# A change to a kernel

A Trainium2 kernel in Tile. Each change is traced through the code before it is run; then its result is given, and at the end why.

## The inputs

From the reference program:

~~~python
D_MODEL = 2048
BATCH = 1
SEQ = 512
DEPTH = 1
HEAD_DIM = 128
CONV_WIDTH = D_MODEL // 2
CONV_GROUPS = CONV_WIDTH // HEAD_DIM
DIL_PAIRS = ((128, 1), (512, 4), (2048, 16))
N_DIL = len(DIL_PAIRS)
HEADS_PER_DIL = (D_MODEL // 2) // HEAD_DIM
N_PAT_HEADS = N_DIL * HEADS_PER_DIL
ATTN_OUT_WIDTH = HEADS_PER_DIL * HEAD_DIM
MIX_WIDTH = CONV_WIDTH + ATTN_OUT_WIDTH
QKV_WIDTH = N_PAT_HEADS * HEAD_DIM
PROJ_WIDTH = 3 * CONV_WIDTH + 3 * QKV_WIDTH
SPLITS = [CONV_WIDTH, 2 * CONV_WIDTH, 3 * CONV_WIDTH,
          3 * CONV_WIDTH + QKV_WIDTH, 3 * CONV_WIDTH + 2 * QKV_WIDTH]
D_FF = 256 * (-(-(8 * D_MODEL) // (3 * 256)))
N_BUCKETS = 32
MAX_DISTANCE = 2048
BLK = 128
LN_EPS = 1e-5
ALPHA = (2 * DEPTH) ** 0.25
BETA = (8 * DEPTH) ** -0.25
kernel_name = "hybrid_conv_dilated_attn_deepnorm_layer"
_drawn_inputs = setup_inputs
def setup_inputs(seed: int = 0) -> dict:
    key = jax.random.key(seed)
    ks = jax.random.split(key, 13)
    f32 = jnp.float32
    col_scale = jnp.concatenate([
        jnp.full((CONV_WIDTH,), BETA, f32),
        jnp.ones((2 * CONV_WIDTH + 2 * QKV_WIDTH,), f32),
        jnp.full((QKV_WIDTH,), BETA, f32)])
    return {
        "x": jax.random.normal(ks[0], (BATCH, SEQ, D_MODEL), f32),
        "w_in": jax.random.normal(ks[1], (DEPTH, D_MODEL, PROJ_WIDTH), f32) * (D_MODEL ** -0.5) * col_scale,
        "conv_mix_w": jax.random.normal(ks[2], (DEPTH, 3, CONV_WIDTH), f32) * (3 ** -0.5),
        "w_out": jax.random.normal(ks[3], (DEPTH, MIX_WIDTH, D_MODEL), f32) * (MIX_WIDTH ** -0.5) * BETA,
        "ln1_g": 1.0 + 0.02 * jax.random.normal(ks[4], (DEPTH, D_MODEL), f32),
        "ln1_b": 0.02 * jax.random.normal(ks[5], (DEPTH, D_MODEL), f32),
        "w_up": jax.random.normal(ks[6], (DEPTH, D_MODEL, 2 * D_FF), f32) * (D_MODEL ** -0.5) * BETA,
        "ffn_conv_w": jax.random.normal(ks[7], (DEPTH, 3, 2 * D_FF), f32) * (3 ** -0.5),
        "ffn_conv_b": 0.02 * jax.random.normal(ks[8], (DEPTH, 2 * D_FF), f32),
        "w_down": jax.random.normal(ks[9], (DEPTH, D_FF, D_MODEL), f32) * (D_FF ** -0.5) * BETA,
        "ln2_g": 1.0 + 0.02 * jax.random.normal(ks[10], (DEPTH, D_MODEL), f32),
        "ln2_b": 0.02 * jax.random.normal(ks[11], (DEPTH, D_MODEL), f32),
        "rel_bias": 0.2 * jax.random.normal(ks[12], (N_BUCKETS, N_PAT_HEADS), f32),
    }
def setup_inputs(seed=0):
    import zlib
    import numpy as np
    out = dict(_drawn_inputs(seed))
    spreads = {}
    factors = {'ln1_g': 7.775,
     'ln1_b': 7.433,
     'ffn_conv_b': 8.0,
     'ln2_g': 8.202,
     'ln2_b': 8.328,
     'rel_bias': 8.0}
    for name, (base, spread) in spreads.items():
        noise = np.random.default_rng([zlib.crc32(name.encode()), seed]).standard_normal(out[name].shape)
        drawn = base * np.exp(spread * noise) if base else spread * noise
        out[name] = __import__('jax').numpy.asarray(drawn.astype(out[name].dtype))
    for name, factor in factors.items():
        out[name] = (out[name] * factor).astype(out[name].dtype)
    return out
~~~

## The kernel

This version passes the check below.

~~~python
import functools
import math
from contextlib import ExitStack
import numpy as np
import concourse.bass as bass
import concourse.tile as tile
from concourse import mybir
from concourse.masks import make_identity
from concourse._compat import with_exitstack
F32 = mybir.dt.float32
F32R = mybir.dt.float32r
AF = mybir.ActivationFunctionType
OP = mybir.AluOpType
AX = mybir.AxisListType
P = 128
D = 2048
S = 512
KT = D // P
NH = 8
NCONV = 8
DFF = 5632
FT = DFF // P
ALPHA = 2.0 ** 0.25
EPS = 1e-5
QSCALE = P ** -0.5
NEG = -3.0e38
BLK = 2048
LA, LB = 383, 255
LTOT = LA + 2 * LB
def _pairs():
    out = []
    for j in range(0, NCONV, 2):
        out += [("u", j, 0), ("c", j, 0), ("b", j, 0)]
    for h in range(0, NH, 2):
        for g in range(3):
            out += [("q", h, g), ("k", h, g), ("v", h, g)]
    return out
def _tile_col(kind, a, g):
    if kind in "ubc":
        return {"u": 0, "b": 8, "c": 16}[kind] + a
    return 24 + {"q": 0, "k": 24, "v": 48}[kind] + g * NH + a
PAIRS = _pairs()
NP1 = len(PAIRS)
UNIT = 1024
NWARM = 6
XS, XL, XF, XR = 4, (0, 0, 1, 4), (1, 2, 3, 6), (7, 9, 11, 12)
HF, HR = 3, (6, 8, 10, 12)
RING = 4
RAWS = 3
PRE1, PRE3 = (1, 5), (1, 5)
PROD = {1: ("A11", "B11", "x1"), 5: ("S1", "T1", "x3"), 6: ("S2", "T2", "x1"), 3: ("S4", "B22", "x3"),
        7: ("S3", "T3", "x1"), 4: ("A22", "T4", "x4"), 2: ("A12", "B21", "x2"),
        "a": ("A11", "B11", "x2"), "b": ("A12", "B21", "x2"), "c": ("A11", "B12", "x3"), "d": ("A12", "B22", "x3"),
        "e": ("S3", "B11", "x4"), "g": ("A22", "B21", "x4"), "f": ("S3", "B12", "x1"), "h": ("A22", "B22", "x1")}
SNAP = {1: ("m", 0), 5: ("m", 1), 7: ("n", 0), 6: ("n", 1)}
MAIN = [1, 5, 6, 3, 7, 4, 2]
LAST = [1, 5, 2, 6, 3, 7, 4]
PLAIN = ["bg", "dh", "e", "f"]
def _plain(seq):
    return isinstance(seq[0], str)
def _banks(q):
    return {"m" if PROD[i][2] in ("x1", "x2") else "n" for i in (q if isinstance(q, str) else [q])}
class Chunks:
    def __init__(self, tiles, j):
        self.tiles, self.j = tiles, j
    def __getitem__(self, at):
        k = at[1]
        if isinstance(k, slice):
            return self.tiles[k.start // 2][:, self.j]
        return self.tiles[k // 2][:, self.j, k % 2]
@with_exitstack
def layer_kernel(ctx: ExitStack, tc: tile.TileContext, xT, x, w_in, w_out, w_up, w_down, cw, fw, lnp, lnc, table,
                 onehot, mask, out):
    nc = tc.nc
    ctx.enter_context(tc.manual_schedule())
    mm = nc.tensor.matmul
    const = ctx.enter_context(tc.tile_pool(name="const", bufs=1))
    wpool = ctx.enter_context(tc.tile_pool(name="wpool", bufs=RING))
    psum = ctx.enter_context(tc.tile_pool(name="psum", bufs=1, space=bass.MemoryType.PSUM))
    dram = ctx.enter_context(tc.tile_pool(name="dram", bufs=1, space=bass.MemoryType.DRAM))
    uid = [0]
    def nm(s):
        uid[0] += 1
        return f"{s}_{uid[0]}"
    def mkpool(stack, name, side="left"):
        return stack.enter_context(tc.tile_pool(name=name, bufs=1, reuse_waits="tile", side=side))
    def bank(i):
        return psum.tile([P, 512], F32, tag=f"bk{i}", name=nm(f"bk{i}"))
    free_banks = list(range(8))
    def get_bank():
        i = free_banks.pop(0)
        return i, bank(i)
    qkv_d = dram.tile([NH, P, 9, S], F32, name="qkv_d")
    yc_d = dram.tile([P, NCONV, S], F32, name="yc_d")
    part_d = dram.tile([4, P, 4, 512], F32, name="part_d")
    n_d = dram.tile([4, P, D], F32, name="n_d")
    act_d = dram.tile([P, FT, S], F32, name="act_d")
    seq_d = dram.tile([3, NH, P, 384], F32, name="seq_d")
    stA_d = dram.tile([NH, S, 2], F32, name="stA_d")
    stB_d = dram.tile([NH, S, 2], F32, name="stB_d")
    ident = const.tile([P, P], F32, name="ident")
    cw_t = const.tile([P, NCONV, 3], F32, name="cw_t")
    fw_t = const.tile([P, 2 * FT, 4], F32, name="fw_t")
    gb_t = const.tile([P, KT, 2], F32, name="gb_t")
    raws, ops, extra = [], [], {}
    st = {"load": 0, "front": 0, "back": 0, "used": 0, "ringed": 0, "freed": 0}
    class Raw:
        def __init__(self, src, cols):
            self.src, self.cols, self.left, self.tile = src, cols, 0, None
            raws.append(self)
    def load_ok():
        n = st["load"]
        return n < len(raws) and (n < RAWS or raws[n - RAWS].left == 0)
    def load_next():
        r = raws[st["load"]]
        r.tile = wpool.tile([P, 2 * UNIT], F32, tag="raw", name=nm("raw"), bufs=RAWS)
        nc.sync.dma_start(r.tile[:, :r.cols], r.src)
        st["load"] += 1
    def tt_tile():
        return wpool.tile([P, UNIT], F32, tag="tt", name=nm("tt"), bufs=3)
    class Op:
        def __init__(self, kind, parts, box=None, ext=0):
            self.kind, self.parts, self.box, self.ext = kind, parts, box, ext
            for r, _ in parts:
                r.left += 1
            ops.append(self)
        def view(self, i):
            r, o = self.parts[i]
            while r.tile is None:
                assert load_ok()
                load_next()
            return r.tile[:, o:o + UNIT]
        def front(self):
            v = [self.view(i) for i in range(len(self.parts))]
            if self.kind[0] == "T":
                self.src = tt_tile()
                prev = v[1] if len(v) > 1 else self.box["T1" if self.kind == "T2" else "T2"]
                nc.vector.tensor_sub(self.src, v[0], prev)
                self.box[self.kind] = self.src
            else:
                self.src = v[0]
            if self.ext:
                self.hi = extra[self.ext].tile([P, UNIT], F32R, name=nm("ehi"))
                self.lo = extra[self.ext].tile([P, UNIT], F32R, name=nm("elo"))
            else:
                self.hi = wpool.tile([P, UNIT], F32R, tag="whi", name=nm("whi"), bufs=RING)
                self.lo = wpool.tile([P, UNIT], F32R, tag="wlo", name=nm("wlo"), bufs=RING)
            nc.scalar.activation(self.hi, self.src, AF.Copy)
        def back(self):
            nc.vector.tensor_sub(self.lo, self.src, self.hi.bitcast(F32))
            for r, _ in self.parts:
                r.left -= 1
    def back_upto(n):
        while st["back"] < n:
            ops[st["back"]].back()
            st["back"] += 1
    def pump(upto=None):
        while upto is None or st["front"] < upto:
            while load_ok():
                load_next()
            i = st["front"]
            if i >= len(ops):
                return
            op = ops[i]
            if (op.ext not in extra) if op.ext else (st["ringed"] - st["freed"] >= RING):
                return
            op.front()
            st["front"] += 1
            if not op.ext:
                st["ringed"] += 1
            back_upto(st["front"] - 1)
    def take():
        i = st["used"]
        if st["front"] <= i:
            pump()
        assert st["front"] > i
        back_upto(i + 1)
        st["used"] += 1
        return ops[i]
    def free(op):
        if not op.ext:
            st["freed"] += 1
        pump()
    def wino_ops(src, p, seq):
        if set(seq) <= {1, 2}:
            for q in seq:
                Op("B", [(Raw(src[p, q - 1][:, :UNIT], UNIT), 0)])
            return
        if _plain(seq):
            rows = {}
            for q in seq:
                i, j = int(PROD[q[0]][1][1]) - 1, int(PROD[q[0]][1][2]) - 1
                if i not in rows:
                    rows[i] = Raw(src[p, i], 2 * UNIT)
                Op("B", [(rows[i], j * UNIT)])
            return
        ra, rb = Raw(src[p, 0], 2 * UNIT), Raw(src[p, 1], 2 * UNIT)
        b11, b12, b21, b22 = (ra, 0), (ra, UNIT), (rb, 0), (rb, UNIT)
        parts = {"B11": [b11], "B21": [b21], "B22": [b22], "T1": [b12, b11], "T2": [b22], "T3": [b12, b22],
                 "T4": [b21]}
        box = {}
        for q in seq:
            k = PROD[q][1]
            Op(k, parts[k], box)
    def tm_ops(src, ext=0):
        r = Raw(src, 2 * UNIT)
        for i in range(2):
            Op("W", [(r, i * UNIT)], None, ext)
    def plan(n, nplain, npre):
        pl, wi = range(nplain), range(nplain, nplain + npre)
        seqs = [(p, [1], True) for p in wi] + [(p, ["a", "c"], True) for p in pl] + [(p, [2], True) for p in wi]
        seqs += [(p, PLAIN, False) for p in pl]
        for p in range(nplain, n):
            seqs.append((p, [q for q in (LAST if p == n - 1 else MAIN) if p >= nplain + npre or q > 2], False))
        return seqs
    plan1, plan3 = plan(NP1, *PRE1), plan(FT, *PRE3)
    for p, seq, _ in plan1:
        wino_ops(w_in, p, seq)
    for c in range(4):
        tm_ops(w_out[0, c])
        tm_ops(w_out[1, c])
    for c in range(4):
        tm_ops(w_out[2, c])
    for c in range(4):
        tm_ops(w_out[3, c], 1 if c < 2 else 0)
    for p, seq, _ in plan3:
        wino_ops(w_up, p, seq)
    NQ = FT // 4
    for q in range(NQ):
        for c in range(4):
            tm_ops(w_down[q, c], 2 if q == NQ - 1 and c < 2 else 0)
    def split(hi, lo, src):
        nc.scalar.activation(hi, src, AF.Copy)
        nc.vector.tensor_sub(lo, src, hi.bitcast(F32))
    pending = []
    def later(n, fn):
        pending.append([n, fn])
    def tick(n=1):
        for e in pending:
            e[0] -= n
        due = [e for e in pending if e[0] <= 0]
        pending[:] = [e for e in pending if e[0] > 0]
        for e in due:
            e[1]()
    def flush():
        while pending:
            tick(100)
    pairb = {}
    def region(p, name):
        rg = pairb.setdefault(p, {})
        b = "m" if name in ("x1", "x2") else "n"
        if b not in rg:
            rg[b + "i"], rg[b] = get_bank()
        return rg[b][:, 256:] if name in ("x1", "x3") else rg[b][:, :256]
    def product(p, q, X, last):
        op = take()
        for q in q if isinstance(q, str) else [q]:
            xn, _, reg = PROD[q]
            xh, xl = X[xn]
            first = not _banks(q) & set(pairb.get(p, {}))
            ps = region(p, reg)
            for k in range(8):
                w = slice(k * P, (k + 1) * P)
                mm(ps, op.hi[:, w], xh[:, k], start=first and k == 0, stop=False, skip_group_check=True)
                mm(ps, op.hi[:, w], xl[:, k], start=False, stop=False, skip_group_check=True)
                mm(ps, op.lo[:, w], xh[:, k], start=False, stop=last and k == 7, skip_group_check=True)
        return op
    kept = {}
    def run_pre(pl, X, keep, hook):
        pre = [(p, q) for p, seq, early in pl if early for q in seq]
        for i, (p, q) in enumerate(pre):
            free(product(p, q, X, False))
            if i == len(pre) - 4:
                for r in sorted({p for p, q in pre if q == "a"}):
                    kept[r] = keep()
                    for j, reg in enumerate(("x2", "x3")):
                        nc.scalar.activation(kept[r][:, j], region(r, reg), AF.Copy)
            hook()
    def run_plain(pl, X, otile, done, hook):
        def finish(p):
            o = otile()
            for i, reg in ((0, "x2"), (2, "x3")):
                nc.scalar.activation(o[:, i], region(p, reg), AF.Copy)
            for i, j, reg in ((1, 0, "x4"), (3, 1, "x1")):
                nc.vector.tensor_add(o[:, i], region(p, reg), kept[p][:, j])
            free_banks.extend((pairb[p]["ni"], pairb[p]["mi"]))
            del pairb[p]
            done(p, o)
        for p, seq, pre in pl:
            if pre or not _plain(seq):
                continue
            for i, q in enumerate(seq):
                op = product(p, q, X, not _banks(q) & set().union(*map(_banks, seq[i + 1:])))
                if i == len(seq) - 1:
                    later(2, functools.partial(finish, p))
                free(op)
                tick()
                hook()
    def run_pairs(pl, X, stile, otile, bands, done, hook=None):
        for p, seq, pre in pl:
            if pre or _plain(seq):
                continue
            sn = {b: stile(b).rearrange("p (a t) -> p a t", a=2) for b in "mn"}
            def snap(q):
                b, i = SNAP[q]
                nc.scalar.activation(sn[b][:, i], region(p, PROD[q][2]), AF.Copy)
            if 1 not in seq:
                snap(1)
            box = {"todo": 2}
            def combine(p, b, sn, box):
                if "o" not in box:
                    box["o"] = otile()
                bands(p, box["o"], b, pairb[p][b], sn[b])
                free_banks.append(pairb[p][b + "i"])
                box["todo"] -= 1
                if box["todo"] == 0:
                    del pairb[p]
                    done(p, box["o"])
            sent = set()
            for i, q in enumerate(seq):
                left = set(seq[i + 1:])
                op = product(p, q, X, not _banks(q) & set().union(*map(_banks, left)))
                if q in SNAP:
                    snap(q)
                for b, need in (("m", {7, 2, 5}), ("n", {3, 4, 6, 7})):
                    if b not in sent and not need & left:
                        sent.add(b)
                        later(2, functools.partial(combine, p, b, sn, box))
                free(op)
                tick()
                if hook:
                    hook(p, q)
    def schedule(at):
        n = [0]
        def hook():
            for fn in at.get(n[0], []):
                fn()
            n[0] += 1
        return hook
    def tm_unit(banks, Y, k0, ts, first, last, op):
        for i in range(2):
            yh, yl = Y[k0 + i]
            w = slice(i * 512, (i + 1) * 512)
            for n, t in enumerate(ts):
                tt = slice(t * P, (t + 1) * P)
                mm(banks[n], yh[:, tt], op.hi[:, w], start=first and i == 0, stop=False)
                mm(banks[n], yh[:, tt], op.lo[:, w], start=False, stop=False)
                mm(banks[n], yl[:, tt], op.hi[:, w], start=False, stop=last and i == 1)
    def tm_use(banks, Y, k0, first, last):
        op = take()
        tm_unit(banks, Y, k0, range(4), first, last, op)
        free(op)
    def put(X, name, ks, src):
        nc.scalar.activation(X[name][0][:, ks], src, AF.Copy)
    def low(X, name, ks, src):
        nc.vector.tensor_sub(X[name][1][:, ks], src, X[name][0][:, ks].bitcast(F32))
    def s_raw(pool, n):
        return [pool.tile([P, 2, 2, 256], F32, tag=f"{n}_{i}", name=nm(n)) for i in range(4)]
    def s_alloc(X, pools):
        for n in ("S2", "S4"):
            tiles = [None] * 4
            X[n] = (Chunks(tiles, 0), Chunks(tiles, 1))
        X["pools"] = pools
    def s_first(X, raw, k):
        ks = slice(k, k + 2)
        a11, a21, a22 = raw["S2"][k // 2][:, 0], raw["S4"][k // 2][:, 0], raw["S4"][k // 2][:, 1]
        s3 = tt_tile().rearrange("p (s t) -> p s t", t=256)[:, :2]
        put(X, "A22", ks, a22)
        nc.vector.tensor_sub(s3, a21, a11)
        put(X, "S3", ks, s3)
        low(X, "A22", ks, a22)
        low(X, "S3", ks, s3)
    def s_rest(X, raw, k):
        ks = slice(k, k + 2)
        (a11, a12), (a21, a22) = ([raw[n][k // 2][:, j] for j in range(2)] for n in ("S2", "S4"))
        v = tt_tile().rearrange("p (s t) -> p s t", t=256)
        w = tt_tile().rearrange("p (s t) -> p s t", t=256)
        s1, s2, s4 = v[:, :2], v[:, 2:], w[:, :2]
        nc.vector.tensor_add(s1, a21, a22)
        put(X, "S1", ks, s1)
        nc.vector.tensor_sub(s2, s1, a11)
        nc.vector.tensor_sub(s4, a12, s2)
        for n in ("S2", "S4"):
            X[n][0].tiles[k // 2] = X["pools"][n].tile([P, 2, 2, 256], F32R, tag=f"{n}_{k // 2}", name=nm(n))
        put(X, "S2", ks, s2)
        put(X, "S4", ks, s4)
        low(X, "S1", ks, s1)
        low(X, "S2", ks, s2)
        low(X, "S4", ks, s4)
    def xtile(pool, n):
        return tuple(pool.tile([P, 8, 256], F32R, tag=n + s, name=nm(n + s)) for s in "hl")
    ph1 = ExitStack()
    xp = mkpool(ph1, "xp")
    X = {n: xtile(xp, n) for n in ("A11", "A12", "S1")}
    raw = {n: s_raw(xp, n) for n in ("S2", "S4")}
    X.update((n, xtile(xp, n)) for n in ("S3", "A22"))
    s_alloc(X, {"S2": xp, "S4": xp})
    tps = ExitStack()
    tp = mkpool(tps, "tp1", "right")
    def x_load(i, k):
        nc.sync.dma_start(raw["S2"][k // 2][:, i], xT[:, i, k:k + 2])
    def x_split(i, k):
        n = ("A11", "A12")[i]
        split(X[n][0][:, k:k + 2], X[n][1][:, k:k + 2], raw["S2"][k // 2][:, i])
    wt = tt_tile()[:, :256 + P]
    nc.vector.memset(wt, 0.0)
    nc.scalar.activation(ident[:, 0:1], wt[:, 0:1], AF.Copy)
    i, b = get_bank()
    for _ in range(NWARM):
        mm(b[:, :256], wt[:, :P], wt[:, P:], start=True, stop=True)
    free_banks.insert(0, i)
    def x2_load(i):
        nc.sync.dma_start(raw["S4"][i], xT[:, 2:4, 2 * i:2 * i + 2])
    x_load(0, 0)
    load_next()
    for k in range(2, 8, 2):
        x_load(0, k)
    load_next()
    load_next()
    x2_load(0)
    x_split(0, 0)
    pump(1)
    back_upto(1)
    for k in range(2, 8, 2):
        x_split(0, k)
    pump()
    todo = {}
    def plan_work(i, fn, *args):
        todo.setdefault(i, []).append(functools.partial(fn, *args))
    for i in range(1, 4):
        plan_work(XL[i], x2_load, i)
    for i in range(4):
        plan_work(2 + i // 2, x_load, 1, 2 * i)
        plan_work(XS + i // 2, x_split, 1, 2 * i)
        plan_work(XF[i], s_first, X, raw, 2 * i)
        plan_work(XR[i], s_rest, X, raw, 2 * i)
    hook = schedule(todo)
    def keep1():
        return tp.tile([P, 2, 256], F32, tag="kp", name=nm("kp"), bufs=PRE1[0])
    run_pre(plan1, X, keep1, hook)
    make_identity(nc, ident)
    nc.sync.dma_start(cw_t, cw)
    nc.sync.dma_start(fw_t, fw)
    nc.sync.dma_start(gb_t, lnc)
    def stile1(b):
        return tp.tile([P, 512], F32, tag="s" + b, name=nm("s" + b), bufs=2)
    def otile1():
        return tp.tile([P, 4, 256], F32, tag="o", name=nm("o"), bufs=3)
    def bias_setup(g=0):
        if g == 0:
            held["tb"] = tp.tile([32, 3 * NH], F32, name="tb")
            nc.gpsimd.dma_start(held["tb"], table)
        a, b = [0, LA, LA + LB, LTOT][g:g + 2]
        v = otile1().rearrange("p a b -> p (a b)")
        oh, mk = v[:32, 0:b - a], v[:NH, 512:512 + b - a]
        nc.sync.dma_start(oh, onehot[:, a:b])
        nc.sync.dma_start(mk, mask[:, a:b])
        def finish():
            i, ps = get_bank()
            mm(ps[:NH, :b - a], held["tb"][:, g * NH:(g + 1) * NH], oh, start=True, stop=True)
            nc.vector.tensor_add(mk, ps[:NH, :b - a], mk)
            free_banks.append(i)
            nc.gpsimd.dma_start(seq_d[g, :, :, :b - a], mk[:, None].to_broadcast([NH, P, b - a]))
            if g < 2:
                later(2, lambda: bias_setup(g + 1))
        later(5, finish)
    def bands(p, o, b, ps, sn):
        dst = o[:, 0::3] if b == "m" else o[:, 1:3]
        nc.vector.tensor_add(dst, ps.rearrange("p (a t) -> p a t", a=2), sn)
    def bands1(p, o, b, ps, sn):
        if PAIRS[p][2] == 0:
            return bands(p, o, b, ps, sn)
        ov = o.rearrange("p a t -> p (a t)").rearrange("p (f r m) -> p f r m", f=2, r=4)
        for i in range(2):
            f, h = (i, i) if b == "m" else (i, 1 - i)
            nc.vector.tensor_add(ov[:, f, :, 64 * h:64 * h + 64],
                                 ps[:, 256 * i:256 * i + 256].rearrange("p (m r) -> p r m", r=4),
                                 sn[:, i].rearrange("p (m r) -> p r m", r=4))
    held = {}
    def taps(dst, src, w):
        for sh in (1, 2):
            nc.vector.scalar_tensor_tensor(dst[:, sh:], src[:, :S - sh], w[:, 2 - sh:3 - sh], dst[:, sh:],
                                           op0=OP.mult, op1=OP.add)
    def done1(p, o):
        kind, a, g = PAIRS[p]
        o = o.rearrange("p (f h) t -> p f (h t)", f=2)
        if kind == "u":
            held["u"] = o
        elif kind == "c":
            nc.vector.tensor_mul(o, o, held["u"])
            cc = held["u"]
            for f in range(2):
                nc.scalar.activation(cc[:, f], o[:, f], AF.Copy, scale=cw_t[:, a + f, 2:3])
                later(1 + f, functools.partial(taps, cc[:, f], o[:, f], cw_t[:, a + f]))
            held["c"] = cc
        elif kind == "b":
            nc.vector.tensor_mul(o, o, held["c"])
            nc.gpsimd.dma_start(yc_d[:, a:a + 2], o)
            if a == NCONV - 2:
                bias_setup()
        else:
            slot = 6 + g if kind == "v" else 2 * g + (kind == "k")
            nc.gpsimd.dma_start(qkv_d[a:a + 2, :, slot, :].rearrange("h p t -> p h t"), o)
    run_plain(plan1, X, otile1, done1, hook)
    run_pairs(plan1, X, stile1, otile1, bands1, done1)
    ph1.close()
    ybs, yas, ycs, ats = ExitStack(), ExitStack(), ExitStack(), ExitStack()
    at = mkpool(ats, "at")
    H = {}
    def a_load(h, eng):
        d = H[h] = {}
        d["qk"] = at.tile([P, 6, S], F32, tag="qk", name=nm("qk"), bufs=2)
        d["ba"] = at.tile([P, 384], F32, tag="ba", name=nm("ba"))
        d["bb"] = at.tile([P, 256], F32, tag="bb", name=nm("bb"))
        eng.dma_start(d["qk"], qkv_d[h, :, 0:6, :])
        def toep(g, off, n):
            s = seq_d[g, h]
            return bass.AP(tensor=s.tensor, offset=s.offset + off, ap=[[383, P], [1, n]])
        eng.dma_start(d["ba"][:, 0:P], toep(0, 255, P))
        eng.dma_start(d["ba"][:, P:], toep(0, 127, 256))
        eng.dma_start(d["bb"][:, :P], toep(1, 127, P))
        eng.dma_start(d["bb"][:, P:], toep(2, 127, P))
    def a_loadv(h, eng):
        H[h]["v"] = at.tile([P, 3, S], F32, tag="v", name=nm("v"))
        eng.dma_start(H[h]["v"], qkv_d[h, :, 6:9, :])
    def yc_load(q):
        r = at.tile([P, 4, S], F32, tag="pt", name=nm("ycr"))
        (nc.sync if q else nc.gpsimd).dma_start(r, yc_d[:, 4 * q:4 * q + 4])
        return r
    a_load(0, nc.gpsimd)
    ycr = [yc_load(0)]
    flush()
    tps.close()
    yap = mkpool(yas, "yap", "right")
    ya = [yap.tile([P, 2, S], F32R, tag=f"S2_{i}", name=nm("ya")) for i in range(4)]
    ybp = mkpool(ybs, "ybp", "right")
    yb = ybp.tile([P, 2, 4, S], F32R, name="yb")
    ycp = mkpool(ycs, "ycp", "right")
    yc = [ycp.tile([P, 4, S], F32R, name=nm("yc")) for _ in range(4)]
    Y = []
    for hi, lo in ((yc[0], yc[1]), (yc[2], yc[3])):
        Y += [(hi[:, i], lo[:, i]) for i in range(4)]
    Y += [(ya[i][:, 0], ya[i][:, 1]) for i in range(4)] + [(yb[:, 0, i], yb[:, 1, i]) for i in range(4)]
    def a_scores(h):
        d = H[h]
        qk, ba, bb = d["qk"], d["ba"], d["bb"]
        SA = d["SA"] = at.tile([P, 4, 256], F32, tag="SA", name=nm("SA"), bufs=2)
        SB = d["SB"] = at.tile([P, 4, 256], F32, tag="SB", name=nm("SB"), bufs=2)
        sx = d["st"] = at.tile([P, 2, 8, 2], F32, tag="st", name=nm("st"), bufs=2)
        for pr in range(2):
            ps = bank(4 + pr)
            for i in range(2):
                n = 2 * pr + i
                lo = 0 if n else P
                mm(ps[:, i * 256 + lo:(i + 1) * 256], qk[:, 0, n * P:(n + 1) * P],
                   qk[:, 1, (n - 1) * P + lo:(n + 1) * P], start=True, stop=True)
            if pr == 0:
                nc.vector.scalar_tensor_tensor(SA[:, 0:2].rearrange("p a b -> p (a b)")[:, P:], ps[:, P:], QSCALE,
                                               ba, op0=OP.mult, op1=OP.add)
            else:
                nc.vector.scalar_tensor_tensor(
                    SA[:, 2:4], ps.rearrange("p (a b) -> p a b", a=2), QSCALE,
                    ba[:, None, P:].to_broadcast([P, 2, 256]), op0=OP.mult, op1=OP.add)
        for pr in range(2):
            ps = bank(6 + pr)
            for i in range(2):
                r = 2 * pr + i
                rs = slice(r * P, (r + 1) * P)
                for g in range(2):
                    o = i * 256 + g * P
                    mm(ps[:, o:o + P], qk[:, 2 + 2 * g, rs], qk[:, 3 + 2 * g, rs], start=True, stop=True)
            nc.vector.scalar_tensor_tensor(
                SB[:, 2 * pr:2 * pr + 2], ps.rearrange("p (a b) -> p a b", a=2), QSCALE,
                bb[:, None, :].to_broadcast([P, 2, 256]), op0=OP.mult, op1=OP.add)
        nc.vector.tensor_reduce(sx[:, 0, 0:1, 0], SA[:, 0, P:], axis=AX.X, op=OP.max, negate=True)
        nc.vector.tensor_reduce(sx[:, 0, 1:4, 0], SA[:, 1:], axis=AX.X, op=OP.max, negate=True)
        nc.vector.tensor_reduce(sx[:, 0, 4:8, 0], SB, axis=AX.X, op=OP.max, negate=True)
        for n in range(4):
            lo = 0 if n else P
            nc.scalar.activation(SA[:, n, lo:], SA[:, n, lo:], AF.Exp, bias=sx[:, 0, n, 0:1],
                                 accum_out=sx[:, 0, n, 1:2])
        for n in range(4):
            nc.scalar.activation(SB[:, n], SB[:, n], AF.Exp, bias=sx[:, 0, 4 + n, 0:1],
                                 accum_out=sx[:, 0, 4 + n, 1:2])
        with nc.allow_non_contiguous_dma(reason="softmax statistics"):
            nc.gpsimd.dma_start(stA_d[h].rearrange("(n i) s -> i n s", n=4), sx[:, 0, 0:4, :])
            nc.gpsimd.dma_start(stB_d[h].rearrange("(m r) s -> m r s", r=4), sx[:, 0, 4:8, :])
            nc.gpsimd.dma_start(sx[:, 1, 0:4, :], stB_d[h].rearrange("(n i) s -> i n s", n=4))
            nc.gpsimd.dma_start(sx[:, 1, 4:8, :], stA_d[h].rearrange("(m r) s -> m r s", r=4))
    def a_norm(h):
        d = H[h]
        sx = d["st"]
        w = at.tile([P, 8, 8], F32, tag="sw", name=nm("sw"), bufs=2)
        nmx, dd, ez, zz, f = w[:, 0], w[:, 1:3], w[:, 3:5], w[:, 5], w[:, 6]
        nc.vector.tensor_tensor(nmx, sx[:, 0, :, 0], sx[:, 1, :, 0], op=OP.min)
        for i in range(2):
            nc.vector.tensor_sub(dd[:, i], nmx, sx[:, i, :, 0])
        nc.scalar.activation(dd, dd, AF.Exp)
        nc.vector.tensor_mul(ez, dd, sx[:, :, :, 1])
        nc.vector.tensor_add(zz, ez[:, 0], ez[:, 1])
        nc.vector.reciprocal(zz, zz)
        nc.vector.tensor_mul(f, dd[:, 0], zz)
        for n in range(4):
            lo = 0 if n else P
            nc.vector.tensor_scalar(d["SA"][:, n, lo:], d["SA"][:, n, lo:], f[:, n:n + 1], None, op0=OP.mult)
        for n in range(4):
            nc.vector.tensor_scalar(d["SB"][:, n], d["SB"][:, n], f[:, 4 + n:5 + n], None, op0=OP.mult)
    def a_tr(h):
        d = H[h]
        pt = d["pt"] = at.tile([P, 16, P], F32, tag="pt", name=nm("pt"))
        vt = d["vt"] = at.tile([P, 12, P], F32, tag="vt", name=nm("vt"))
        for g in range(3):
            ps = bank(4 + g)
            for i in range(4):
                nc.tensor.transpose(ps[:, i * P:(i + 1) * P], d["v"][:, g, i * P:(i + 1) * P], ident)
            nc.scalar.activation(vt[:, 4 * g:4 * g + 4].rearrange("p a b -> p (a b)"), ps, AF.Copy)
        for q in range(4):
            ps = bank(4 + (3 + q) % 4)
            src = d["SA"] if q < 2 else d["SB"]
            lo = P if q == 0 else 0
            for i in range(lo // P, 4):
                n, s = 2 * (q % 2) + i // 2, (i % 2) * P
                nc.tensor.transpose(ps[:, i * P:(i + 1) * P], src[:, n, s:s + P], ident)
            dst = pt[:, 4 * q:4 * q + 4].rearrange("p a b -> p (a b)")
            if q % 2 == 0:
                nc.scalar.activation(dst[:, lo:], ps[:, lo:], AF.Copy)
            else:
                nc.vector.tensor_copy(dst, ps)
    def a_pv(h):
        d = H[h]
        pt, vt = d["pt"], d["vt"]
        pa, pb = bank(4), bank(5)
        for n in range(4):
            o = slice(n * P, (n + 1) * P)
            if n:
                mm(pa[:, o], vt[:, n - 1], pt[:, 2 * n], start=True, stop=False)
            mm(pa[:, o], vt[:, n], pt[:, 2 * n + 1], start=(n == 0), stop=True)
        for r in range(4):
            o = slice(r * P, (r + 1) * P)
            mm(pb[:, o], vt[:, 4 + r], pt[:, 8 + 2 * r], start=True, stop=False)
            mm(pb[:, o], vt[:, 8 + r], pt[:, 9 + 2 * r], start=False, stop=True)
        sa = at.tile([P, S], F32, tag="sa", name=nm("sa"))
        nc.scalar.activation(sa, pa, AF.Copy)
        nc.vector.tensor_add(sa.rearrange("p (m r) -> p m r", r=4), pb.rearrange("p (r m) -> p m r", r=4),
                             sa.rearrange("p (m r) -> p m r", r=4))
        split(Y[NCONV + h][0], Y[NCONV + h][1], sa)
    xv = x.rearrange("(t p) d -> t p d", p=P)
    fl = {"n": 0, "banks": None}
    def fill():
        n = fl["n"]
        c, u = divmod(n, 4)
        fl["n"] += 1
        if u == 0:
            fl["banks"] = [bank(t) for t in range(4)]
        banks = fl["banks"]
        if n >= 16:
            tm_use(banks, Y, NCONV + 2 * u, u == 0, u == 1)
            return
        if u == 0:
            for t in range(4):
                fl[t] = at.tile([P, 512], F32, tag="xc", name=nm("xc"), bufs=4)
                nc.gpsimd.dma_start(fl[t], xv[t, :, c * 512:(c + 1) * 512])
        tm_use(banks, Y, 2 * u, u == 0, u == 3)
    def partial_out():
        n = fl["n"]
        if n % 4 or n > 16:
            return
        for t in range(4):
            nc.vector.scalar_tensor_tensor(fl[t], fl[t], ALPHA, fl["banks"][t], op0=OP.mult, op1=OP.add)
            nc.gpsimd.dma_start(part_d[t, :, n // 4 - 1], fl[t])
    def yc_split(q):
        for i in range(2):
            ks = slice(2 * i, 2 * i + 2)
            split(yc[2 * q][:, ks], yc[2 * q + 1][:, ks], ycr[q][:, ks])
    yc_split(0)
    for s in range(NH + 2):
        if s < NH:
            a_scores(s)
        if s + 1 < NH:
            a_load(s + 1, nc.sync)
        if s == 0:
            ycr.append(yc_load(1))
        if s < NH or s > NH:
            fill()
        if 0 < s <= NH:
            a_norm(s - 1)
        if s > 1:
            a_pv(s - 2)
        if s <= NH:
            fill()
        if s == 0:
            yc_split(1)
        if 0 < s <= NH:
            a_tr(s - 1)
            if s % 2:
                partial_out()
        if s < NH:
            a_loadv(s, nc.sync)
    banks = fl["banks"]
    ats.close()
    ycs.close()
    a1s, chs, zas, zbs, exs = (ExitStack() for _ in range(5))
    a1p = mkpool(a1s, "a1p")
    A1h = a1p.tile([P, 2, 8, 256], F32R, tag="h", name="A1h")
    A1l = a1p.tile([P, 2, 8, 256], F32R, tag="l", name="A1l")
    chp = mkpool(chs, "chp")
    zbp = mkpool(zbs, "zbp")
    zap = mkpool(zas, "zap")
    def otile3():
        return chp.tile([P, 4, 256], F32, tag="o", name=nm("o"), bufs=2)
    def keep3():
        return stile3().rearrange("p (a t) -> p a t", a=2)
    def stile3(b=None):
        return zbp.tile([P, 512], F32, tag="z", name=nm("z"), bufs=8)
    def ztile(t):
        return stile3() if t >= 2 else zap.tile([P, 512], F32, tag="z", name=nm("z"), bufs=8)
    z = [[ztile(t) for c in range(4)] for t in range(4)]
    for c in range(4):
        for t in range(4):
            nc.gpsimd.dma_start(z[t][c], part_d[t, :, c])
    extra[1] = mkpool(exs, "ex1", "right")
    bst = const.tile([P, 4, 4, 6], F32, name="bst")
    lst = const.tile([P, 4, 8], F32, name="lst")
    eps_t = lst[:, 0, 7:8]
    nc.vector.memset(eps_t, EPS)
    def ln_stats(t, fill=()):
        w = lst[:, t]
        v, sd, r, a = w[:, 2:3], w[:, 3:4], w[:, 4:5], w[:, 5:6]
        steps = [lambda: nc.vector.reciprocal(r, sd),
                 lambda: nc.vector.scalar_tensor_tensor(a, r, v, r, op0=OP.mult, op1=OP.mult),
                 lambda: nc.vector.tensor_scalar(a, a, -0.5, 1.5, op0=OP.mult, op1=OP.add),
                 lambda: nc.vector.tensor_mul(r, r, a)]
        nc.vector.bn_aggr(w[:, 0:2], bst[:, t])
        nc.scalar.activation(sd, w[:, 1:2], AF.Sqrt, bias=eps_t)
        nc.vector.tensor_scalar(v, w[:, 1:2], EPS, None, op0=OP.add)
        for i, step in enumerate(steps):
            if fill:
                fill[i]()
            step()
    def ln_norm(t):
        w = lst[:, t]
        nc.vector.scalar_tensor_tensor(w[:, 6:7], w[:, 0:1], -1.0, w[:, 4:5], op0=OP.mult, op1=OP.mult)
        for c in (0, 2, 1, 3):
            nc.scalar.activation(z[t][c], z[t][c], AF.Identity, bias=w[:, 6:7], scale=w[:, 4:5])
    free_banks[:] = [4, 5, 6, 7]
    def z_add(t, c, ps, stats):
        nc.vector.tensor_add(z[t][c], z[t][c], ps)
        if stats:
            nc.vector.bn_stats(bst[:, t, c], z[t][c])
    ids = [0, 1, 2, 3]
    for c in range(4):
        if c:
            got = [get_bank() for _ in range(4)]
            ids, banks = [i for i, _ in got], [b for _, b in got]
            tm_use(banks, Y, NCONV, True, False)
            tm_use(banks, Y, NCONV + 2, False, True)
        for t in range(4):
            z_add(t, c, banks[t], False)
        free_banks.extend(ids)
    def tail_group(Yq, mid, done, late):
        us = [take() for _ in range(8)]
        for t in range(4):
            for j, c in enumerate((2, 3, 0, 1) if t == 3 else range(4)):
                i, b = get_bank()
                for q in range(2):
                    tm_unit([b], Yq, 2 * q, [t], q == 0, q == 1, us[2 * c + q])
                nc.vector.tensor_add(z[t][c], z[t][c], b)
                free_banks.append(i)
                mid(t, j, 0)
                nc.vector.bn_stats(bst[:, t, c], z[t][c])
                mid(t, j, 1)
                if t == 3:
                    for q in range(2):
                        free(us[2 * c + q])
                    if j == 0 and late:
                        done(2)
            if t != 2 or not late:
                done(t)
    def tr_k(k, half, dst):
        i, ps = get_bank()
        for a in range(2):
            for u in range(2):
                kk = k + 8 * a
                nc.tensor.transpose(ps[:, (2 * a + u) * P:(2 * a + u + 1) * P],
                                    z[2 * half + u][kk // 4][:, kk % 4 * P:(kk % 4 + 1) * P], ident)
        for a in range(2):
            kk = k + 8 * a
            nc.scalar.activation(dst[k // 2][:, a, k % 2], ps[:, a * 256:(a + 1) * 256], AF.Identity,
                                 bias=gb_t[:, kk, 1:2], scale=gb_t[:, kk, 0:1])
        free_banks.append(i)
    def ln1(t):
        ln_stats(t)
        ln_norm(t)
        for c in range(4):
            nc.gpsimd.dma_start(n_d[t, :, c * 512:(c + 1) * 512], z[t][c])
    raw = {"S2": s_raw(yap, "S2")}
    def half1(t, c, when):
        n = 4 * t + c - 8
        if when == 0 or not 0 <= n < 4:
            return
        for k in (2 * n, 2 * n + 1):
            tr_k(k, 0, raw["S2"])
        ks = slice(2 * n, 2 * n + 2)
        split(A1h[:, :, ks], A1l[:, :, ks], raw["S2"][n])
    tail_group(Y[12:], half1, ln1, True)
    exs.close()
    ybs.close()
    zas.close()
    xrs = ExitStack()
    xrp = mkpool(xrs, "xrp", "right")
    raw["S4"] = s_raw(xrp, "S4")
    X = {n: xtile(xrp, n) for n in ("A22", "S1")}
    s_alloc(X, {"S2": yap, "S4": xrp})
    s3p = mkpool(zas, "s3p")
    X["S3"] = xtile(s3p, "S3")
    X["A11"], X["A12"] = (A1h[:, 0], A1l[:, 0]), (A1h[:, 1], A1l[:, 1])
    todo = {}
    for i in range(4):
        plan_work(HF + 2 * i, tr_k, 2 * i, 1, raw["S4"])
        plan_work(HF + 2 * i + 1, tr_k, 2 * i + 1, 1, raw["S4"])
        plan_work(HF + 2 * i + 1, s_first, X, raw, 2 * i)
        plan_work(HR[i], s_rest, X, raw, 2 * i)
    hook = schedule(todo)
    run_pre(plan3, X, keep3, hook)
    YG, act = {}, {}
    def act_load(q, pool, tag, eng):
        act[q] = pool.tile([P, 4, S], F32, tag=tag, name=nm("ar"))
        eng.dma_start(act[q], act_d[:, 4 * q:4 * q + 4, :])
    def act_split(q, ah, al):
        for i in range(2):
            ks = slice(2 * i, 2 * i + 2)
            split(ah[:, ks], al[:, ks], act[q][:, ks])
        YG[q] = [(ah[:, i], al[:, i]) for i in range(4)]
    def act_first(p, q):
        if p < FT - 1:
            return
        if q == 2:
            act_load(0, xrp, "S1h", nc.gpsimd)
            act_load(1, xrp, "S1l", nc.gpsimd)
            for s in "hl":
                act[s] = a1p.tile([P, 2, 4, S], F32R, tag=s, name=nm("A" + s))
        if q in (6, 3):
            n = (6, 3).index(q)
            act_split(n, act["h"][:, n], act["l"][:, n])
    def done3(j, o):
        o = o.rearrange("p (f h) t -> p f (h t)", f=2)
        cv = [stile3() for _ in range(2)]
        for f in range(2):
            ft = j + f * FT
            nc.scalar.activation(cv[f], o[:, f], AF.Identity, bias=fw_t[:, ft, 3:4], scale=fw_t[:, ft, 2:3])
        def gate():
            taps(cv[1], o[:, 1], fw_t[:, j + FT])
            nc.scalar.activation(cv[1], cv[1], AF.Silu)
        def mul():
            nc.vector.tensor_mul(cv[0], cv[0], cv[1])
            nc.gpsimd.dma_start(act_d[:, j, :], cv[0])
        later(1, gate)
        later(2, lambda: taps(cv[0], o[:, 0], fw_t[:, j]))
        later(3, mul)
    run_plain(plan3, X, otile3, done3, hook)
    run_pairs(plan3, X, stile3, otile3, bands, done3, act_first)
    xrs.close()
    yas.close()
    ds, es, gs = ExitStack(), ExitStack(), ExitStack()
    zp = mkpool(ds, "zp", "right")
    z = [[zp.tile([P, 512], F32, name=nm("zz")) for c in range(4)] for t in range(4)]
    ids = {}
    def down_unit(q, c):
        got = [get_bank() for _ in range(4)]
        for i in range(2):
            tm_use([b for _, b in got], YG[q], 2 * i, i == 0, i == 1)
            tick()
        for t in range(4):
            if q == 0:
                nc.scalar.activation(z[t][c], got[t][1], AF.Copy)
            else:
                z_add(t, c, got[t][1], False)
            free_banks.append(got[t][0])
    down_unit(0, 0)
    flush()
    zas.close()
    zbs.close()
    chs.close()
    dp = mkpool(ds, "dp")
    act["ah2"] = dp.tile([P, 4, S], F32R, name="ah2")
    act["al2"] = dp.tile([P, 4, S], F32R, name="al2")
    gp = mkpool(ds, "gp")
    np_ = mkpool(gs, "np")
    gb = {}
    def load_gb(r):
        for i in range(2):
            gb[i] = gp.tile([P, D], F32, tag=f"gb{i}", name=nm("gb"))
            nc.sync.dma_start(gb[i], lnp[r + i:r + i + 1, :].to_broadcast([P, D]))
    def residual(t, c):
        cs = slice(c * 512, (c + 1) * 512)
        r = np_.tile([P, 512], F32, tag="n", name=nm("n"), bufs=4)
        nc.gpsimd.dma_start(r, n_d[t, :, cs])
        def add():
            nc.vector.tensor_mul(r, r, gb[0][:, cs])
            nc.vector.tensor_add(r, r, gb[1][:, cs])
            nc.vector.scalar_tensor_tensor(z[t][c], r, ALPHA, z[t][c], op0=OP.mult, op1=OP.add)
        later(3, add)
    for q in range(NQ - 1):
        for c in range(4):
            if q + c == 0:
                continue
            down_unit(q, c)
            if c == 1 and q + 2 < NQ:
                if q == 0:
                    load_gb(0)
                b = (q + 2) % 3
                act_load(q + 2, dp, "ar", nc.sync)
                if b == 2:
                    act_split(q + 2, act["ah2"], act["al2"])
                else:
                    act_split(q + 2, act["h"][:, b], act["l"][:, b])
            if 1 <= q <= 4:
                residual(q - 1, c)
        if q == 5:
            flush()
            gs.close()
            extra[2] = mkpool(es, "ex2")
            load_gb(2)
    ov = out.rearrange("(t p) d -> t p d", p=P)
    def affine(t, c, i):
        cs = slice(c * 512, (c + 1) * 512)
        w = lst[:, t]
        if i == 0:
            nc.vector.scalar_tensor_tensor(z[t][c], z[t][c], w[:, 0:1], gb[0][:, cs], op0=OP.subtract, op1=OP.mult)
        else:
            nc.vector.scalar_tensor_tensor(z[t][c], z[t][c], w[:, 4:5], gb[1][:, cs], op0=OP.mult, op1=OP.add)
            nc.sync.dma_start(ov[t, :, cs], z[t][c])
    def between(t, j, when):
        if 0 < t < 3:
            affine(t - 1, j, when)
    def ln2(t):
        if t < 2:
            return ln_stats(t)
        ln_stats(t, [functools.partial(affine, t, c, 0) for c in range(4)])
        for c in range(4):
            affine(t, c, 1)
    tail_group(YG[NQ - 1], between, ln2, False)
    es.close()
    ds.close()
    a1s.close()
N_BUCKETS = 32
MAX_DISTANCE = 2048
def _bucket(dist):
    max_exact = N_BUCKETS // 2
    n = np.maximum(dist, 1).astype(np.float32)
    large = max_exact + (np.log(n / max_exact) / math.log(MAX_DISTANCE / max_exact)
                         * (N_BUCKETS - max_exact)).astype(np.int32)
    large = np.minimum(large, N_BUCKETS - 1)
    return np.where(dist < max_exact, dist, large).astype(np.int32)
def _bias_constants():
    oh = np.zeros((N_BUCKETS, LTOT), np.float32)
    mk = np.zeros((NH, LTOT), np.float32)
    offs = [0, LA, LA + LB]
    for g in range(3):
        n = LA if g == 0 else LB
        steps = (255 if g == 0 else 127) - np.arange(n)
        if g == 0:
            ok, dist = (steps >= 0) & (steps <= 128), steps
        elif g == 1:
            ok, dist = steps >= 0, 4 * steps
        else:
            ok, dist = (steps >= 0) & (steps % 4 == 0), 4 * steps
        bk = _bucket(np.maximum(dist, 0))
        for j in range(n):
            if ok[j]:
                oh[bk[j], offs[g] + j] = 1.0
            else:
                mk[:, offs[g] + j] = NEG
    return oh, mk
_INS = ["xT", "x", "w_in", "w_out", "w_up", "w_down", "cw", "fw", "lnp", "lnc", "table", "onehot", "mask"]
def kernel(x, w_in, conv_mix_w, w_out, ln1_g, ln1_b, w_up, ffn_conv_w, ffn_conv_b, w_down, ln2_g, ln2_b, rel_bias):
    import concourse.bacc as bacc
    from concourse.bass_utils import run_bass_kernel_spmd
    c = np.ascontiguousarray
    a = {}
    x2 = np.asarray(x)[0]
    a["x"] = c(x2)
    a["xT"] = c(x2.T.reshape(2, 8, P, 2, 256).transpose(2, 3, 0, 1, 4).reshape(P, 4, 8, 256))
    wi = np.asarray(w_in)[0].reshape(2, 8, P, 96, P)
    cols = np.array([_tile_col(k, h + f, g) for k, h, g in PAIRS for f in range(2)])
    wi = wi[:, :, :, cols, :].reshape(2, 8, P, 48, 2, P)
    a["w_in"] = c(wi.transpose(3, 0, 2, 4, 1, 5).reshape(48, 2, P, BLK))
    wo = np.asarray(w_out)[0].reshape(4, 4, P, 4, 512)
    a["w_out"] = c(wo.transpose(0, 3, 2, 1, 4).reshape(4, 4, P, BLK))
    wu = np.asarray(w_up)[0].reshape(2, 8, P, 2, FT, P)
    a["w_up"] = c(wu.transpose(4, 0, 2, 3, 1, 5).reshape(FT, 2, P, BLK))
    wd = np.asarray(w_down)[0].reshape(11, 4, P, 4, 512)
    a["w_down"] = c(wd.transpose(0, 3, 2, 1, 4).reshape(11, 4, P, BLK))
    a["cw"] = c(np.asarray(conv_mix_w)[0].reshape(3, NCONV, P).transpose(2, 1, 0))
    fwb = np.concatenate([np.asarray(ffn_conv_w)[0], np.asarray(ffn_conv_b)], axis=0)
    a["fw"] = c(fwb.reshape(4, 2 * FT, P).transpose(2, 1, 0))
    a["lnp"] = c(np.concatenate([np.asarray(v) for v in (ln1_g, ln1_b, ln2_g, ln2_b)], axis=0))
    lc = np.concatenate([np.asarray(ln1_g), np.asarray(ln1_b)], axis=0)
    a["lnc"] = c(lc.reshape(2, KT, P).transpose(2, 1, 0))
    a["table"] = c(np.asarray(rel_bias))
    a["onehot"], a["mask"] = _bias_constants()
    nc = bacc.Bacc("TRN2", target_bir_lowering=False, num_devices=1)
    arrays, args = {}, []
    for name in _INS:
        v = a[name]
        arrays[f"in_{name}_dram"] = v
        args.append(nc.dram_tensor(f"in_{name}_dram", v.shape, mybir.dt.from_np(v.dtype), kind="ExternalInput").ap())
    args.append(nc.dram_tensor("out_0_dram", (S, D), F32, kind="ExternalOutput").ap())
    with tile.TileContext(nc) as tc:
        layer_kernel(tc, *args)
    r = run_bass_kernel_spmd(nc, [arrays], core_ids=[0])
    return r.results[0]["out_0_dram"].reshape(1, S, D)
~~~

## The check

Each version is built for the chip and then run in the instruction-level simulator with its race detector on. The run must end, and the outputs must be finite and agree with the reference within bounds. A version can fail by a data race, a semaphore race, a deadlock, NaN or inf, wrong values, a read of memory that it has not written, or a refusal by the build. The simulator fills memory that was never written with NaN and refuses most reads of bytes that still belong to an earlier tile. Tile gives a tile its slot at its first write; tiles of one tag take their slots in the order in which the code first writes them, while other ready work may be reordered; a deadlock over slots is found when the kernel is built.

## Change 1, to the kernel above

~~~diff
--- before.py
+++ after.py
@@ -95,7 +95,7 @@
     part_d = dram.tile([4, P, 4, 512], F32, name="part_d")
     n_d = dram.tile([4, P, D], F32, name="n_d")
     act_d = dram.tile([P, FT, S], F32, name="act_d")
-    seq_d = dram.tile([3, NH, P, 384], F32, name="seq_d")
+    seq_d = dram.tile([3, NH, 384], F32, name="seq_d")
     stA_d = dram.tile([NH, S, 2], F32, name="stA_d")
     stB_d = dram.tile([NH, S, 2], F32, name="stB_d")
     ident = const.tile([P, P], F32, name="ident")
@@ -460,7 +460,7 @@
             mm(ps[:NH, :b - a], held["tb"][:, g * NH:(g + 1) * NH], oh, start=True, stop=True)
             nc.vector.tensor_add(mk, ps[:NH, :b - a], mk)
             free_banks.append(i)
-            nc.gpsimd.dma_start(seq_d[g, :, :, :b - a], mk[:, None].to_broadcast([NH, P, b - a]))
+            nc.gpsimd.dma_start(seq_d[g, :, :b - a], mk)
             if g < 2:
                 later(2, lambda: bias_setup(g + 1))
         later(5, finish)
@@ -515,7 +515,7 @@
         eng.dma_start(d["qk"], qkv_d[h, :, 0:6, :])
         def toep(g, off, n):
             s = seq_d[g, h]
-            return bass.AP(tensor=s.tensor, offset=s.offset + off, ap=[[383, P], [1, n]])
+            return bass.AP(tensor=s.tensor, offset=s.offset + off, ap=[[-1, P], [1, n]])
         eng.dma_start(d["ba"][:, 0:P], toep(0, 255, P))
         eng.dma_start(d["ba"][:, P:], toep(0, 127, 256))
         eng.dma_start(d["bb"][:, :P], toep(1, 127, P))
~~~

### Trace

1. The hunks in order.
 - `seq_d` goes from `[3, NH, P, 384]` to `[3, NH, 384]`: DRAM pool, F32, 9216 elements where there were 1,179,648.
 - The store in `finish()` becomes `seq_d[g, :, :b - a]` from `mk`, with no broadcast. It stays on the gpsimd queue, and its source stays in the tag "o" slot.
 - The read pattern in `toep` becomes `[[-1, P], [1, n]]` in place of `[[383, P], [1, n]]`. `s = seq_d[g, h]` now has one dimension, and only its tensor and offset are used.

2. Shapes of the store. `v` views an `otile1` tile as [128, 1024], and `mk = v[:NH, 512:512 + b - a]`. For g = 0, `b - a` = 383, so mk is [8, 383] and the destination is [8, 383]. For g = 1 and g = 2 both sides are [8, 255]. The highest column of v touched is 894, below 1024. Both sides are F32, so there is no cast. DRAM rows start 384 elements apart, and mk's partitions come from dim 0. The destination names each element once.

3. Does the new pattern give the same values? Before, partition i started at off + 383i. With rows of 384 that is row i, column off − i, and every row held the same sequence. Now partition i starts at off − i in the single row. Element (i, c) is sequence[off − i + c] both ways. Trips for off = 255: i = 0 starts at 255, i = 64 at 191, i = 127 at 128. For off = 127 the starts are 127, 63 and 0.

4. Does any read touch unwritten bytes or leave its row?
 - `toep(0, 255, P)` spans 128 to 382.
 - `toep(0, 127, 256)` spans 0 to 382. Columns 0 to 382 are written for g = 0.
 - `toep(1, 127, P)` and `toep(2, 127, P)` span 0 to 254. Columns 0 to 254 are written for g = 1 and 2.
 Column 383, and columns 255 to 383 for g > 0, stay unwritten but are never read. For g = 0, h = 0 the lowest address is element 0 of the tensor. For g = 2, h = 7 the base is 23·384 = 8832 and the top is 9086, below 9216. This closes exactly, with no spare element at the bottom.

5. Are the stores traced before the reads? `bias_setup()` runs at the last conv "b" pair, after `if a == NCONV - 2:`. The three finishes need about 5+2+5+2+5 = 19 ticks. Thirty-six q/k/v pairs follow, almost all with seven ticks each, so all three stores precede `a_load(0, nc.gpsimd)`. Heads 1 to 7 load later on sync. The common gpsimd queue would not order data by itself: the Trainium skill, on DMA engines, says a dependent DMA needs the first one's completion semaphore. Tile generates that from the overlap of accesses to `seq_d`.

6. Could the descending step hide the overlap? The store for g covers rows h = 0 to 7. Even a span taken only from the first address to the last address of the pattern lies inside written columns: off to off for n = 128, or off to off + 128 for n = 256. So it meets the store too. The read's base also remains in its own g and h row. No printed line separates these accesses from tracking, and the pattern still names `s.tensor`.

7. Is a step of −1 legal for a DMA source? It is on the DRAM side, where dim 0 is not an SBUF partition; the destinations `d["ba"]` and `d["bb"]` keep partitions in dim 0. The last dim stays contiguous, so each partition gives one run of 512 or 1024 bytes. Overlapping runs are reads only, and the Trainium skill's DMA page lets a source repeat. It states no sign restriction on a DRAM step for a plain copy; whether the builder accepts one is not shown. This remains a residual risk, not a found fault.

8. Slot life. `mk` is still read by one DMA, so the tag "o" release keeps its reader; the copy is merely smaller. The `ba` and `bb` tiles keep their writers, sizes and consumers in `a_scores`. No PSUM bank or matmul changes.

9. Weighing. The values are identical element by element, every read lies in written columns, and the store-to-read dependency remains. The riskiest new access is `ap=[[-1, P], [1, n]]` at off = 127, whose last partition begins at column 0; it is closed by the store `seq_d[g, :, :b - a]`, which starts at column 0. If the change fails, a refusal of the negative step at the build would come first. The forecast is a pass.

Verdict before the run: it passes the check (chance of passing: 68 in 100).

### Result

The version was refused by the build.

~~~text
ValueError: I-10941: neuron-cc cannot compile the DMA traced at kernel.py:519. Its source access pattern on seq_d_73 is [[-1, 128], [1, 128]] ([step, count] in elements, after Bass reshaped it to match the other side), starting at element 255. Dim 0 has a step of -1, and only a later dim may step backwards through DRAM. Issue one DMA for each step of dim 0, or copy in forward order and reorder afterwards (a matmul with a flipped identity reverses the partitions of finite values).
  line 1011, in kernel: r = run_bass_kernel_spmd(nc, [arrays], core_ids=[0])
~~~

## Trying a fix

The message names the source pattern on `seq_d_73`, [[-1, 128], [1, 128]] from element 255: the first `toep` read in `a_load`. The line `ap=[[-1, P], [1, n]]` set it off, since dim 0 may not step backwards through DRAM. The other three `toep` reads share that line. Step 7 left this as a risk. A repair can read forwards from one stored row, then reverse partitions. From off − 127 with step 1, partition j holds element off − 127 + j + c; j = 127 − i gives the wanted off − i + c. A flipped identity does that in two matmuls per head. Putting the reversal on the last dim instead would make every element its own descriptor. Restoring 128 copies would undo the change.

~~~diff
--- before.py
+++ after.py
@@ -71,5 +71,5 @@
 @with_exitstack
 def layer_kernel(ctx: ExitStack, tc: tile.TileContext, xT, x, w_in, w_out, w_up, w_down, cw, fw, lnp, lnc, table,
-                 onehot, mask, out):
+                 onehot, mask, flip, out):
     nc = tc.nc
     ctx.enter_context(tc.manual_schedule())
@@ -516,5 +516,5 @@
         def toep(g, off, n):
             s = seq_d[g, h]
-            return bass.AP(tensor=s.tensor, offset=s.offset + off, ap=[[-1, P], [1, n]])
+            return bass.AP(tensor=s.tensor, offset=s.offset + off - (P - 1), ap=[[1, P], [1, n]])
         eng.dma_start(d["ba"][:, 0:P], toep(0, 255, P))
         eng.dma_start(d["ba"][:, P:], toep(0, 127, 256))
@@ -528,4 +528,6 @@
         (nc.sync if q else nc.gpsimd).dma_start(r, yc_d[:, 4 * q:4 * q + 4])
         return r
+    held["flip"] = tt_tile()[:, :P]
+    nc.sync.dma_start(held["flip"], flip)
     a_load(0, nc.gpsimd)
     ycr = [yc_load(0)]
@@ -545,4 +547,8 @@
         d = H[h]
         qk, ba, bb = d["qk"], d["ba"], d["bb"]
+        for i, t, n in ((6, ba, 384), (7, bb, 256)):
+            ps = bank(i)
+            mm(ps[:, :n], held["flip"], t, start=True, stop=True)
+            nc.scalar.activation(t, ps[:, :n], AF.Copy)
         SA = d["SA"] = at.tile([P, 4, 256], F32, tag="SA", name=nm("SA"), bufs=2)
         SB = d["SB"] = at.tile([P, 4, 256], F32, tag="SB", name=nm("SB"), bufs=2)
@@ -973,5 +979,5 @@
                 mk[:, offs[g] + j] = NEG
     return oh, mk
-_INS = ["xT", "x", "w_in", "w_out", "w_up", "w_down", "cw", "fw", "lnp", "lnc", "table", "onehot", "mask"]
+_INS = ["xT", "x", "w_in", "w_out", "w_up", "w_down", "cw", "fw", "lnp", "lnc", "table", "onehot", "mask", "flip"]
 def kernel(x, w_in, conv_mix_w, w_out, ln1_g, ln1_b, w_up, ffn_conv_w, ffn_conv_b, w_down, ln2_g, ln2_b, rel_bias):
     import concourse.bacc as bacc
@@ -1000,4 +1006,5 @@
     a["table"] = c(np.asarray(rel_bias))
     a["onehot"], a["mask"] = _bias_constants()
+    a["flip"] = c(np.eye(P, dtype=np.float32)[::-1])
     nc = bacc.Bacc("TRN2", target_bir_lowering=False, num_devices=1)
     arrays, args = {}, []
~~~

All four reads now step forwards and stay inside written columns: 128 to 382, 0 to 382, and 0 to 254 twice. The flip matrix takes a "tt" slot idle during attention, so SBUF does not grow. Each product fits one bank, 384 or 256 columns, evacuated before the scores take banks 6 and 7. The new risks are the value NEG = -3.0e38 passing through a matmul, which stays finite, and the added slot turns. A pass is likely. Chance of passing: 82 in 100.

The patched version passed the check.

The run confirms that the forward reads build and that the outputs agree with the reference within bounds; the patched version was not run on a chip. The patch cures the fault for the check and keeps the single stored row per head and pattern. It gives up loads that arrive ready to use: each head adds two matmuls and two copies through banks 6 and 7, and the kernel gains the input `flip`.

## Why change 1 failed

The rule comes from the message: in a DMA's DRAM pattern, dim 0 may not step backwards, and only a later dim may. The backward step in dim 0 decides the case: every address was in bounds. Before the change, 128 stored copies in rows of 384 protected these lines: a forward step of 383 moves one row down and one column back.

On a chip. The build refuses this version, so no program exists and nothing reaches a chip.

The trace in hindsight. Step 7 went wrong. It asked whether a step of −1 is legal and answered "It is on the DRAM side, where dim 0 is not an SBUF partition". That took the absence of an SBUF partition rule as permission, though the same step admitted that acceptance by the builder "is not shown". The printed code held a clue: it stored every sequence P times and read it with a step of 383, a layout whose effect is to avoid a negative step. The step did not ask why. That was a hint and not a proof. Step 9 did name this refusal as the first failure if any, but its forecast of a pass was wrong. It called the read at off = 127 the riskiest and closed it on its bounds, while the build refused the read at off = 255 for its step, which all four reads share.

Step 6's "span taken only from the first address to the last address" holds on recount, but does not bear on the result. The counts in steps 2 to 4 hold too, and the patched version relies on the same bounds.

To carry over. When a change makes a DMA step backwards through DRAM, check the sign of dim 0 in its DRAM pattern, as reshaped to match the other side: the build refuses a backward step there, even when every address is in bounds, while a later dim may step backwards.
